# A change to a kernel

A Trainium2 kernel in Tile. Each change is traced through the code before it is run; then its result is given, and at the end why.

## The inputs

From the reference program:

~~~python
D_MODEL = 1024
BATCH = 1
SEQ = 256
DEPTH = 2
PLE_DIM = 256
ROPE_THETA = 500000.0
NORM_EPS = 1e-6
Q_BLOCK = 128
DA_HEADS = 4
DA_DQK = 64
DA_DV = 2 * DA_DQK
DA_ROT = DA_DQK // 4
SSD_HEADS = 8
SSD_HEADDIM = 64
SSD_DINNER = SSD_HEADS * SSD_HEADDIM
SSD_GROUPS = 2
SSD_DSTATE = 128
SSD_CONV = 4
SSD_CHUNK = 128
SSD_CONV_DIM = SSD_DINNER + 2 * SSD_GROUPS * SSD_DSTATE
GLA_HEADS = 4
GLA_DK = 64
GLA_DV = 128
GLA_GATE_RANK = 16
GLA_GATE_NORMALIZER = 16.0
GLA_CHUNK = 64
DA_WIDTH = DA_HEADS * DA_DV
GLA_WIDTH = GLA_HEADS * GLA_DV
MIX_WIDTH = DA_WIDTH + SSD_DINNER + GLA_WIDTH
D_FF = -(-8 * D_MODEL // (3 * 256)) * 256
IN_SIZES = (
    DA_HEADS * 2 * DA_DQK,
    DA_HEADS * 2 * DA_DQK,
    DA_WIDTH,
    SSD_DINNER,
    SSD_CONV_DIM,
    SSD_HEADS,
    GLA_HEADS * GLA_DK,
    GLA_HEADS * GLA_DK,
    GLA_WIDTH,
    GLA_WIDTH,
    GLA_GATE_RANK,
)
IN_COLS = sum(IN_SIZES)
IN_SPLITS = tuple(int(v) for v in np.cumsum(IN_SIZES)[:-1])
DEPTH_2 = 4
def setup_inputs(seed=0):
    out = dict(first_inputs(seed))
    for name, value in second_inputs(seed + 1).items():
        if name != "x":
            out[name + "_2"] = value
    return out
def setup_inputs(seed=0):
    import zlib
    import numpy as np
    out = dict(_drawn_inputs(seed))
    spreads = {}
    factors = {'da_q_norm': 5.793,
     'da_k_norm': 5.641,
     'da_lambda_q1': 4.074,
     'da_lambda_k2': 3.647,
     'da_sub_norm': 5.756,
     'ssd_conv_b': 2.928,
     'ssd_norm': 4.26,
     'gla_b_gate': 8.0,
     'gla_norm': 7.303,
     'ffn_norm': 3.312,
     'norm_gain_2': 7.431,
     'moba_qk_gain_2': 8.0,
     'swa_qk_gain_2': 8.0,
     'swa_sinks_2': 200.0}
    for name, (base, spread) in spreads.items():
        noise = np.random.default_rng([zlib.crc32(name.encode()), seed]).standard_normal(out[name].shape)
        drawn = base * np.exp(spread * noise) if base else spread * noise
        out[name] = __import__('jax').numpy.asarray(drawn.astype(out[name].dtype))
    for name, factor in factors.items():
        out[name] = (out[name] * factor).astype(out[name].dtype)
    return out
~~~

## The kernel

This version passes the check below. Parts that the changes do not touch are left out, as marked.

~~~python
# ... lines 1 to 5 stand in the diff
from concourse import mybir
from concourse._compat import with_exitstack
F32 = mybir.dt.float32
F32R = mybir.dt.float32r
BF16 = mybir.dt.bfloat16
I32 = mybir.dt.int32
AF = mybir.ActivationFunctionType
OP = mybir.AluOpType
AX = mybir.AxisListType
PSUM = bass.MemoryType.PSUM
S = 256
D = 1024
FF = 2816
TW = 2048
# ... lines 20 to 23 left out
KINDS = ("sb", "moba", "swa", "sb")
KIND_J = (0, 0, 0, 1)
# ... lines 26 to 32 left out
    for mp in range(FF // 256):
# ... lines 34 to 43 left out
def out_tiles(key, src, i, nk, rows=None):
    out = []
    for half in range(2):
# ... lines 47 to 53 left out
def tile_specs():
    sp = []
    for i in range(2):
        key = f"a{i}"
# ... lines 58 to 70 left out
    for i in range(4):
        key, kind, j = f"b{i}", KINDS[i], KIND_J[i]
# ... lines 73 to 139 left out
def pack(inp):
    inp = {k: np.asarray(v) for k, v in inp.items()}
    specs = tile_specs()
    ws = np.empty((len(specs), 128, TW), np.float32)
    for n, (_, src, i, blocks) in enumerate(specs):
# ... lines 145 to 150 left out
    ada = np.ascontiguousarray(
# ... lines 152 to 155 left out
    def col(key, v):
        o, n = COLS[key]
        cols[:, o:o + n] = np.asarray(v).reshape(n, 128).T
# ... lines 159 to 192 left out
class Net:
    def __init__(self, ctx, tc, A):
        self.tc, self.nc, self.A = tc, tc.nc, A
        nc = self.nc
        self.const = ctx.enter_context(tc.tile_pool(name="const", bufs=1))
        self.raw = ctx.enter_context(tc.tile_pool(name="raw", bufs=3))
        self.spl = ctx.enter_context(tc.tile_pool(name="spl", bufs=4))
        self.araw = ctx.enter_context(tc.tile_pool(name="araw", bufs=2))
        self.act = ctx.enter_context(tc.tile_pool(name="act", bufs=1))
        self.wk = ctx.enter_context(tc.tile_pool(name="wk", bufs=2))
        self.ps = {k: ctx.enter_context(tc.tile_pool(name=k, bufs=n, space=PSUM))
                   for k, n in (("st", 1), ("mm", 3), ("sp", 3), ("pt", 1))}
        self.tid = {k: n for n, (k, _, _, _) in enumerate(tile_specs())}
# ... lines 206 to 211 left out
            nc.sync.dma_start(self.x[m], A["xt"][:, 2 * m:2 * m + 2, :])
        nc.sync.dma_start(self.cols, A["cols"])
        nc.sync.dma_start(self.cf, A["cf"])
# ... lines 215 to 220 stand in the diff
        self.load_rows(self.r2, 2 * NROW1)
    def col(self, key, j=0, n=1):
        o, w = COLS[key]
        return self.cols[:, o + j:o + j + n]
# ... lines 225 to 227 left out
    def row(self, key, j=0, n=None):
        o, w = ROWS[key]
        t, o = (self.r2, o - 2 * NROW1) if o >= 2 * NROW1 else (self.r1, o % NROW1)
        return t[:, o + j:o + j + (w if n is None else n)]
    def slot(self, shape, name, tags, dtype=F32):
        n = self.turn.get(name, 0)
        self.turn[name] = n + 1
        return self.act.tile(shape, dtype, tag=tags[n % len(tags)], name=name)
    def c(self, key):
        o, w = CF[key]
        return self.cf[:, o:o + w]
    def b(self, key):
        o, w = CB[key]
        return self.cb[:, o:o + w]
    def t(self, shape, name, dtype=F32, bufs=None, pool=None):
        kw = {} if bufs is None else {"bufs": bufs}
# ... lines 244 to 250 stand in the diff
        parts = []
        for h in range(2):
            wh = self.spl.tile([128, TW // 2], F32R, tag="wh", name="wh")
            wl = self.spl.tile([128, TW // 2], F32R, tag="wl", name="wl")
            src = raw[:, h * (TW // 2):(h + 1) * (TW // 2)]
            if dve:
                nc.vector.tensor_copy(wh, src)
            else:
# ... lines 259 to 264 stand in the diff
        return get
    def mm3(self, out, a, b, start, stop, **kw):
# ... lines 267 to 273 stand in the diff
    def rsqrt(self, ss, n, mean, name):
        v = self.nc.vector
        w = self.t([128, 4, n], name, bufs=2)
        m, h, y, q = w[:, 0], w[:, 1], w[:, 2], w[:, 3]
        v.tensor_scalar(m, ss, mean, EPS, op0=OP.mult, op1=OP.add)
        v.tensor_scalar(y.bitcast(I32), m.bitcast(I32), -0.5, 1597463007.0, op0=OP.mult, op1=OP.add)
        v.tensor_scalar(h, m, -0.5, None, op0=OP.mult)
        for _ in range(3):
            if n <= 2:
# ... lines 283 to 285 left out
                for c in cs:
                    v.scalar_tensor_tensor(y[:, c], q[:, c], 1.5, y[:, c], op0=OP.add, op1=OP.mult)
            else:
                v.tensor_tensor(q, y, y, op=OP.mult)
                v.tensor_tensor(q, q, h, op=OP.mult)
                v.scalar_tensor_tensor(y, q, 1.5, y, op0=OP.add, op1=OP.mult)
        return y
    def stat(self, m, c):
        nc = self.nc
        if m == 0 and c == 0:
            self.ss = self.bank("st")
        sq = self.t([128, S], "sqc", bufs=2)
        nc.scalar.activation(sq, self.x[m][:, c], AF.Square)
        for t in range(2):
# ... lines 300 to 312 stand in the diff
            lo = self.t([128, 2, S], f"al{m}", F32R, pool=self.act)
            out += [(hi[:, c], lo[:, c]) for c in range(2)]
        later = []
        for k, (hi, lo) in enumerate(out):
            if k % 2 == 0:
                pair = self.slot([128, 2, S], "ntmp", ("hh10", "hl10", "hh9", "hl9"))
            tmp = pair[:, k % 2]
            nc.vector.scalar_tensor_tensor(tmp, self.x[k // 2][:, k % 2], gain[:, k:k + 1], rb, op0=OP.mult, op1=OP.mult)
            if shift is None:
                nc.scalar.activation(hi, tmp, AF.Copy)
            else:
                nc.scalar.activation(hi, tmp, AF.Identity, bias=shift[:, k:k + 1])
            later.append((hi, lo, tmp, k))
        for hi, lo, tmp, k in later:
            if shift is None:
                nc.vector.tensor_sub(lo, tmp, hi.bitcast(F32))
# ... lines 329 to 337 stand in the diff
            hi = self.t([128, 2, S], f"ah{m}", F32R, pool=self.act)
            lo = self.t([128, 2, S], f"al{m}", F32R, pool=self.act)
# ... lines 340 to 346 stand in the diff
            k = 2 * m + c
            if gate is None:
                nc.vector.tensor_add(x[:, c], x[:, c], ps[:, c])
# ... lines 350 to 395 stand in the diff
            hs += [(hi[:, c], lo[:, c]) for c in range(2)]
# ... lines 397 to 413 stand in the diff
        c = self.A["c"]
        nc.gpsimd.dma_start(self.ca, bass.AP(tensor=c.tensor, offset=c.offset, ap=[[0, 128], [1, D]]))
        nc.scalar.activation(self.ca, self.ca, AF.Silu)
        self.mods = [self.const.tile([128, 48], F32, name=f"mod{i}") for i in range(4)]
        self.ada_n = 0
    def ada_step(self, n=1):
        nc = self.nc
        for _ in range(n):
            i, j = divmod(self.ada_n, 48)
            if i == 4:
                return
            self.ada_n += 1
            raw = self.araw.tile([128, D], F32, tag="araw", name="araw")
            nc.sync.dma_start(raw, self.A["ada"][48 * i + j])
            with self.tc.issue_after(self.last):
                nc.vector.scalar_tensor_tensor(raw, raw, 1.0, self.ca, op0=OP.mult, op1=OP.mult,
                                               accum_out=self.mods[i][:, j:j + 1])
    def ada(self, i):
        nc = self.nc
        self.ada_step(max(0, 48 * (i + 1) - self.ada_n))
        mod = self.mods[i]
        nc.vector.tensor_add(mod, mod, self.col(("ada_b", i), 0, 48))
        res = {}
        for n, nm in enumerate(("sh1", "sc1", "g1", "sh2", "sc2", "g2")):
            res[nm] = mod[:, 8 * n:8 * n + 8]
        for h, nm in enumerate(("sc1", "sc2")):
            g = self.t([128, 8], f"gain{i}{h}", pool=self.const)
            nc.vector.scalar_tensor_tensor(g, res[nm], 1.0, self.col(("norm_gain", i, h), 0, 8),
                                           op0=OP.add, op1=OP.mult)
            res[nm] = g
        return res
    def qzero(self):
        self.qz = []
        for j in range(2):
            q = self.const.tile([128, 2, 2, S], F32, name=f"qz{j}")
# ... lines 449 to 457 stand in the diff
    def av(self, yp, c, s, v, j, a):
        mm = self.nc.tensor.matmul
        o = yp[64 * s:64 * s + 64, c]
        mm(o, v[:, 0, j * 64:j * 64 + 64], a[:, 0:256], start=True, stop=False, skip_group_check=True)
        mm(o[:, 128:256], v[:, 1, j * 64:j * 64 + 64], a[:, 256:384], start=False, stop=True, skip_group_check=True)
    def put_y(self, g, ps):
        hi = self.t([128, 2, S], f"hh{g}", F32R, pool=self.act)
# ... lines 465 to 506 stand in the diff
        ident, mask = self.b("ident"), self.b("mlt")
        yp = self.c2(self.bank("st"))
        for c in range(2):
            for s in range(2):
                zp = self.bank("sp")
                z0, z1, z = zp[:, 0:256], zp[:, 256:384], zp[:, 0:384]
                kw = dict(skip_group_check=True)
                mm(z0, kt[:, c, 0:128], q[:, c, s], start=True, stop=False, **kw)
                mm(z1, kt[:, c, 128:256], q[:, c, s, 128:256], start=False, stop=False, **kw)
                mm(z0[:, 0:128], ident, mask, start=False, stop=False, **kw)
                mm(z1, ident, mask, start=False, stop=True, **kw)
                e = self.t([128, 384], "sbe", bufs=4)
                nc.scalar.activation(e, z, AF.Abs)
                nc.scalar.activation(e, e, AF.Exp, scale=-1.0)
                nc.scalar.activation(e, e, AF.Ln, bias=1.0)
                sp = e
                nc.vector.scalar_tensor_tensor(sp, z, 0.0, e, op0=OP.max, op1=OP.add)
# ... lines 524 to 530 left out
    def rot_tables(self, key, name):
# ... lines 532 to 536 left out
        for n in range(2):
            g1 = self.row((name,), 64 * n, 32)[:, None, :].to_broadcast([128, 2, 32])
            g2 = self.row((name,), 64 * n + 32, 32)[:, None, :].to_broadcast([128, 2, 32])
            nc.vector.tensor_mul(ta[:, n, :, 0:32], cos, g1)
            nc.vector.tensor_mul(ta[:, n, :, 32:64], cos, g2)
            nc.vector.scalar_tensor_tensor(tb[:, n, :, 0:32], sin, -1.0, g2, op0=OP.mult, op1=OP.mult)
            nc.vector.tensor_mul(tb[:, n, :, 32:64], sin, g1)
        return ta, tb
    def head_stats(self, ps, ss, n):
# ... lines 546 to 565 stand in the diff
            tmp = self.slot(shape, "rx", ("hh6", "hl6"))
            rr = r[:, n * w:(n + 1) * w][:, :, None].to_broadcast([128, w, 64])
            nf = nt.rearrange("p t h d -> p (t h) d")
            v.tensor_mul(nf, nf, rr)
            ta, tb = (x[:, which][:, :, None, :] for x in tabs)
            half = [128, 2, nh, 32]
            v.tensor_mul(o, nt, ta.to_broadcast(shape))
            v.tensor_mul(tmp[:, :, :, 0:32], nt[:, :, :, 32:64], tb[:, :, :, 0:32].to_broadcast(half))
            v.tensor_mul(tmp[:, :, :, 32:64], nt[:, :, :, 0:32], tb[:, :, :, 32:64].to_broadcast(half))
            v.tensor_add(o, o, tmp)
            out.append(o)
        return out
    def flip(self, o, npair):
        ps = self.bank("pt")
        pv = ps[:, 0:npair * 256].rearrange("p (c s) -> p c s", s=S)
        for t in range(2):
            for c in range(npair):
                self.nc.tensor.transpose(pv[:, c, t * 128:(t + 1) * 128],
                                         o[:, t, 2 * c:2 * c + 2].rearrange("p h d -> p (h d)"), self.c("ident"))
        return pv
    def soft_heads(self, g, q, kt, v, own_kv, sinks=None):
        nc, mm = self.nc, self.nc.tensor.matmul
        ident, mask = self.b("ident"), self.b("mqk")
        kw = dict(skip_group_check=True)
        yp = self.c2(self.bank("st"))
        for c in range(2):
            for s in range(2):
# ... lines 593 to 607 left out
                else:
                    sink, nsink = sinks
                    nc.vector.scalar_tensor_tensor(nm, mx, -0.125, nsink[:, hd:hd + 1].to_broadcast([128, 2]),
                                                   op0=OP.mult, op1=OP.min)
                e = self.t([128, 384], "sbe", bufs=4)
                nc.scalar.activation(e[:, 0:128], sp[:, 0:128], AF.Exp, scale=0.125, bias=nm[:, 0:1],
                                     accum_out=sm[:, 0:1])
                nc.scalar.activation(e[:, 128:384], sp[:, 128:384], AF.Exp, scale=0.125, bias=nm[:, 1:2],
                                     accum_out=sm[:, 1:2])
                if sinks is not None:
                    es = self.t([128, 2], "ses", bufs=4)
                    nc.scalar.activation(es, nm, AF.Exp, bias=sink[:, hd:hd + 1])
# ... lines 620 to 624 left out
                pt = self.bank("pt")
                for n in range(3):
                    nc.tensor.transpose(pt[:, 128 * n:128 * n + 128], p[:, 128 * n:128 * n + 128], self.c("ident"))
                a = self.t([128, 384], "att", bufs=3)
# ... lines 629 to 643 stand in the diff
        def flip(x):
            o, v = x
            q = self.put_q(self.flip(o[0], 2), 2)
            kt = self.slot([128, 2, S], "kt", ("hh7", "hl7"))
# ... lines 648 to 682 stand in the diff
        nc.gpsimd.dma_start(w, self.A["pos"])
        pf = self.const.tile([128, 2], F32, name="posf")
# ... lines 685 to 690 left out
        c2 = float(np.float32(round((2 * math.pi - c1) * 2 ** 19) / 2 ** 19))
        c3 = 2 * math.pi - c1 - c2
        big = 12582912.0
        for s in (16384.0, 1.0):
            v.tensor_scalar(k, ang, 1.0 / (2 * math.pi * s), big, op0=OP.mult, op1=OP.add)
            v.tensor_scalar(k, k, big, None, op0=OP.subtract)
            for cc in (c1, c2, c3):
                v.scalar_tensor_tensor(ang, k, -cc * s, ang, op0=OP.mult, op1=OP.add)
        v.tensor_scalar(ang, ang, -3.1415925, 3.1415925, op0=OP.max, op1=OP.min)
        nc.scalar.activation(k, ang, AF.Abs)
        v.tensor_scalar(k, k, -1.0, math.pi / 2, op0=OP.mult, op1=OP.add)
        nc.scalar.activation(self.sinp, ang, AF.Sin)
        nc.scalar.activation(self.cosp, k, AF.Sin)
    def tm512(self, key, a):
        ps = [self.bank() for _ in range(2)]
        for h in range(2):
            wt = self.w(*key, h)
# ... lines 708 to 717 left out
    def put_chunks(self, m, cs, ts, ps, gain=None):
        nc = self.nc
        hi, lo = (x[:, cs, ts] for x in self.y_pair(m))
# ... lines 721 to 742 left out
        nc.scalar.activation(e, e, AF.Exp, scale=-1.0)
        nc.scalar.activation(e, e, AF.Ln, bias=1.0)
        return e
    def ssd(self, i, xc, zs, sm):
        nc, v, mm = self.nc, self.nc.vector, self.nc.tensor.matmul
        ident = self.c("ident")
        kw = dict(skip_group_check=True)
# ... lines 750 to 779 left out
        pb = self.bank("sp")
# ... lines 781 to 792 left out
        for t in range(2):
            ts = slice(t * 128, (t + 1) * 128)
            py = self.bank("st")
            for g in range(2):
# ... lines 797 to 799 left out
                md = self.t([128, 4, 128], "sg", bufs=3)
# ... lines 801 to 829 left out
            gain = self.row(("ssd_norm", i))
# ... lines 831 to 833 left out
            pt = self.bank("pt")
# ... lines 835 to 882 left out
    def da_flip(self, o, hp):
        pv = self.bank("sp").rearrange("p (c s) -> p c s", c=2)
# ... lines 885 to 890 left out
    def da_heads(self, hp, q, kt, vv, nlam, gsub):
        nc, v, mm = self.nc, self.nc.vector, self.nc.tensor.matmul
        ident, mask = self.b("ident"), self.b("mqk")
        kw = dict(skip_group_check=True)
        yp = self.bank("st").rearrange("p (t h d) -> p t h d", t=2, h=2)
        for c in range(2):
# ... lines 897 to 899 left out
            for s in range(2):
# ... lines 901 to 905 left out
                two = slice(2 * s, 2 * s + 2)
# ... lines 907 to 920 left out
            pt = self.bank("pt")
            for n in range(3):
                nc.tensor.transpose(pt[:, 128 * n:128 * n + 128], d[:, 128 * n:128 * n + 128], self.c("ident"))
# ... lines 924 to 937 left out
        pt = self.c2(self.bank("pt"))
        for t in range(2):
            for c in range(2):
                nc.tensor.transpose(pt[:, c, t * 128:(t + 1) * 128], y[:, 2 * t + c], self.c("ident"))
        self.put_chunks(hp, slice(0, 2), slice(0, S), pt, gsub)
    def gla_gates(self, i, sm):
        nc, v, mm = self.nc, self.nc.vector, self.nc.tensor.matmul
# ... lines 945 to 947 left out
        for t in range(2):
            mm(pl[0:16, 128 * t:128 * t + 128], sm[:, t, 8:24], self.c("ident"), start=True, stop=True,
               skip_group_check=True)
        lr = self.t([16, S], "lrt", bufs=1)
        nc.scalar.activation(lr, pl[0:16, 0:256], AF.Copy)
        pg = self.c2(self.bank("sp"))
# ... lines 954 to 961 left out
        nc.scalar.activation(l, l, AF.Exp, scale=-1.0)
        nc.scalar.activation(l, l, AF.Ln, bias=1.0)
# ... lines 964 to 968 left out
    def gla(self, i, pq, pk, cum, vv, gs):
        nc, v, mm = self.nc, self.nc.vector, self.nc.tensor.matmul
        kw = dict(skip_group_check=True)
        ident = self.c("ident")
# ... lines 973 to 977 left out
        nc.scalar.activation(e, cum, AF.Exp, scale=1.0 / 16)
        v.scalar_tensor_tensor(qd, pq, 0.125, e, op0=OP.mult, op1=OP.mult)
# ... lines 980 to 983 left out
        nc.scalar.activation(ki, cum, AF.Exp, scale=-1.0 / 16)
        v.tensor_mul(ki, pk, ki)
        last = c4(cum)[:, :, 63:64]
        dec = self.t([128, 8, 1], "gdec", bufs=1)
        nc.scalar.activation(dec, last, AF.Exp, scale=1.0 / 16)
        v.tensor_sub(c4(ke), last.to_broadcast([128, 8, 64]), c4(cum))
        nc.scalar.activation(ke, ke, AF.Exp, scale=1.0 / 16)
# ... lines 991 to 995 left out
        kt = self.slot([128, 2, S], "gkt", ("hl10",))
# ... lines 997 to 1015 left out
        for t in range(2):
# ... lines 1017 to 1033 left out
            v.tensor_reduce(ss, sq, axis=AX.X, op=OP.add)
            r = self.rsqrt(ss, 4, 1.0 / 128, "nr4")
            y = self.t([128, 4, 128], "sg", bufs=3)
# ... lines 1037 to 1039 left out
            pt = self.bank("pt").rearrange("p (c s) -> p c s", c=4)
            for h in range(4):
                nc.tensor.transpose(pt[:, h], y[:, h], ident)
            for m in range(2):
                self.put_chunks(4 + m, slice(0, 2), ts, pt[:, 2 * m:2 * m + 2], self.col(("gla_norm", i)))
    def first_setup(self):
        nc = self.nc
        self.angles()
        self.gst = []
        for j in range(6):
# ... lines 1050 to 1072 stand in the diff
        sw = self.t([128, 192], "smw", bufs=1)
        nc.gpsimd.dma_start(sw, self.A["wsm"][i].rearrange("p k c -> p (k c)"))
        sh, sl = (self.t([128, 192], n, F32R, bufs=1) for n in ("smh", "sml"))
# ... lines 1076 to 1081 left out
        self.tm(psm, lambda o, n: (sh[:, o:o + n], sl[:, o:o + n]), a, 24)
# ... lines 1083 to 1085 left out
        for nm in ("z", "gg"):
            ps = self.tm512((key, nm), a)
            for t in range(2):
                o = self.t([128, 512], f"fb{nm}{t}", bufs=1)
                nc.scalar.activation(o, ps[t], AF.Silu)
                gates.append(o)
        pk = self.pin_exp()
# ... lines 1093 to 1101 left out
        pq, pkk = self.c2(self.bank()), self.c2(self.bank())
# ... lines 1103 to 1111 left out
        ok = self.da_rotate(self.tm512((key, "k"), a), 1, (ta, tb))
        kts = []
        for hp in range(2):
            kt = self.slot([128, 2, S], "dkt", ("hl6", "hl7"))
            v.tensor_copy(kt, self.da_flip(ok, hp))
            kts.append(kt)
        pv = self.tm512((key, "v"), a)
# ... lines 1119 to 1125 left out
    def ple_p(self, i, key):
        nc = self.nc
        p = self.t([128, 2, S], "sq", bufs=1)
        nc.gpsimd.dma_start(p, self.A["pt"][i])
        ph, pl = (self.t([128, 2, S], n, F32R, bufs=1) for n in ("gv0", "gv1"))
        self.split(ph, pl, p)
        wt = self.w(key, "pp")
        self.pps = []
        for m in range(4):
            ps = self.c2(self.bank("mm" if m % 2 else "sp"))
            for kk in range(2):
                for c in range(2):
                    self.mm3(ps[:, c], wt(kk * 1024 + 256 * m + 128 * c, 128), (ph[:, kk], pl[:, kk]),
                             start=(kk == 0 and c == 0), stop=(kk == 1), skip_group_check=True)
            o = self.t([128, 2, S], ("fbz0", "fbz1", "fbgg0", "fbgg1")[m], bufs=1)
            nc.scalar.activation(o, ps, AF.Copy)
            self.pps.append(o)
# ... lines 1143 to 1165 stand in the diff
        n.block2(i)
    for m in range(4):
        tc.nc.sync.dma_start(out[:, 2 * m:2 * m + 2], n.x[m])
def kernel(**inputs):
    import concourse.bacc as bacc
    from concourse.bass_utils import run_bass_kernel_spmd
# ... lines 1172 to 1174 left out
    for name in _ARGS:
        a = np.ascontiguousarray(packed[name])
        arrays[f"in_{name}_dram"] = a
        A[name] = nc.dram_tensor(f"in_{name}_dram", a.shape, mybir.dt.from_np(a.dtype), kind="ExternalInput").ap()
    out = nc.dram_tensor("out_0_dram", (128, 8, S), F32, kind="ExternalOutput").ap()
# ... lines 1180 to 1184 left out
~~~

## The check

Each version is built for the chip and then run in the instruction-level simulator with its race detector on. The run must end, and the outputs must be finite and agree with the reference within bounds. A version can fail by a data race, a semaphore race, a deadlock, NaN or inf, wrong values, a read of memory that it has not written, or a refusal by the build. The simulator fills memory that was never written with NaN and refuses most reads of bytes that still belong to an earlier tile. Tile gives a tile its slot at its first write; tiles of one tag take their slots in the order in which the code first writes them, while other ready work may be reordered; a deadlock over slots is found when the kernel is built.

## Change 1, to the kernel above

~~~diff
--- before.py
+++ after.py
@@ -1,5 +1,5 @@
 import math
-from contextlib import ExitStack, contextmanager
+from contextlib import ExitStack, nullcontext
 import numpy as np
 import concourse.bass as bass
 import concourse.tile as tile
@@ -215,6 +215,7 @@
         self.ones = self.const.tile([128, 128], F32, name="ones")
         nc.vector.memset(self.ones, 1.0)
         self.turn = {}
+        self.todo, self.nxt = [], None
     def rest(self):
         nc, A = self.nc, self.A
         nc.scalar.dma_start(self.cb, A["cb"])
@@ -244,7 +245,7 @@
         return (pool or self.wk).tile(shape, dtype, tag=name, name=name, **kw)
     def bank(self, tag="mm"):
         return self.ps[tag].tile([128, 512], F32, tag=tag, name=tag)
-    def w(self, *key, dve=False):
+    def w(self, *key, dve=False, shift=None):
         nc = self.nc
         raw = self.raw.tile([128, TW], F32, tag="raw", name="raw")
         nc.sync.dma_start(raw, self.A["ws"][self.tid[key]])
@@ -259,6 +260,11 @@
                 nc.scalar.activation(wh, src, AF.Copy)
             self.last = nc.vector.tensor_sub(wl, src, wh.bitcast(F32)).ins
             parts.append((wh, wl))
+        if shift is not None:
+            s, acc = shift
+            nc.vector.tensor_scalar(acc, raw[:, 0:S], s[:, 0:1], None, op0=OP.mult)
+            for k in range(1, 8):
+                nc.vector.scalar_tensor_tensor(acc, raw[:, S * k:S * k + S], s[:, k:k + 1], acc, op0=OP.mult, op1=OP.add)
         def get(o, n):
             h, o = divmod(o, TW // 2)
             return parts[h][0][:, o:o + n], parts[h][1][:, o:o + n]
@@ -267,7 +273,7 @@
         mm = self.nc.tensor.matmul
         mm(out, a[0], b[0], start=start, stop=False, **kw)
         mm(out, a[0], b[1], start=False, stop=False, **kw)
-        mm(out, a[1], b[0], start=False, stop=stop, **kw)
+        return mm(out, a[1], b[0], start=False, stop=stop, **kw).ins
     def split(self, hi, lo, src):
         self.nc.scalar.activation(hi, src, AF.Copy)
         self.last = self.nc.vector.tensor_sub(lo, src, hi.bitcast(F32)).ins
@@ -300,13 +306,21 @@
             nc.tensor.matmul(self.ss[:, t:t + 1], sq[:, t * 128:(t + 1) * 128], self.ones[:, 0:1],
                              start=(m == 0 and c == 0 and t == 0), stop=(m == 3 and c == 1),
                              skip_group_check=True)
-    def normed(self, gain, shift=None, fill=None):
-        nc = self.nc
+    def stats(self, behind=None):
+        with self.tc.issue_after(behind) if behind is not None else nullcontext():
+            for m in self.todo:
+                for c in range(2):
+                    self.stat(m, c)
+        self.todo = []
+    def spread(self):
         y = self.rsqrt(self.ss[:, 0:2], 2, 1.0 / D, "nrm")
         rb = self.ss[:, 256:512]
         for t in range(2):
-            nc.tensor.matmul(rb[:, t * 128:(t + 1) * 128], y[:, t:t + 1].to_broadcast([128, 128]), self.c("ident"),
-                             start=True, stop=True)
+            self.nc.tensor.matmul(rb[:, t * 128:(t + 1) * 128], y[:, t:t + 1].to_broadcast([128, 128]),
+                                  self.c("ident"), start=True, stop=True)
+        return y, rb
+    def normed(self, rb, gain, shift=None):
+        nc = self.nc
         out = []
         for m in range(4):
             hi = self.t([128, 2, S], f"ah{m}", F32R, pool=self.act)
@@ -329,9 +343,57 @@
             else:
                 nc.vector.scalar_tensor_tensor(lo, tmp, shift[:, k:k + 1], hi.bitcast(F32),
                                                op0=OP.add, op1=OP.subtract)
-        if fill is not None:
-            fill()
         return out
+    def scale(self, m):
+        nc = self.nc
+        gain, first = self.nxt
+        if m == 0:
+            self.pre = []
+        hi, lo = (self.act.tile([128, 2, S], F32R, tag=f"{n}{first + m}", name=f"u{n}") for n in ("hh", "hl"))
+        for c in range(2):
+            g = gain[:, 2 * m + c:2 * m + c + 1]
+            nc.scalar.activation(hi[:, c], self.x[m][:, c], AF.Copy, scale=g)
+            nc.vector.scalar_tensor_tensor(lo[:, c], self.x[m][:, c], g, hi[:, c].bitcast(F32),
+                                           op0=OP.mult, op1=OP.subtract)
+            self.pre.append((hi[:, c], lo[:, c]))
+    def ahead(self, keys, gain, shift=None, tokens=False, banks=("mm", "mm"), dve=False):
+        nc, mm = self.nc, self.nc.tensor.matmul
+        u = self.pre
+        acc = None if shift is None else self.t([128, 2, S], "sg", bufs=3)
+        ws = [self.w(*k, dve=dve, shift=None if shift is None else (shift, acc[:, n])) for n, k in enumerate(keys)]
+        ps = [self.c2(self.bank(b)) for b in banks]
+        make = self.tm_jobs if tokens else self.fm_jobs
+        def part(n, ks):
+            jobs = make(ps[n], ws[n], u, S) if tokens else make(ps[n], ws[n], u)
+            return self.mm3s([j for j in jobs if j[0] in ks], True, 7 in ks)
+        last = part(0, range(4))
+        self.stats(last)
+        last = part(1, range(4))
+        with self.tc.issue_after(last):
+            y, rb = self.spread()
+        part(0, range(4, 8))
+        part(1, range(4, 8))
+        h = self.normed(rb, gain, shift)
+        rbs = self.t([128, S], "sqc", bufs=2)
+        nc.scalar.activation(rbs, rb, AF.Copy)
+        bias = None
+        if shift is not None:
+            pb = self.bank("pt")
+            if tokens:
+                for n in range(2):
+                    mm(pb[:, S * n:S * n + S], self.ones, acc[:, n], start=True, stop=True, skip_group_check=True)
+                bias = self.slot([128, 2, S], "brow", ("hh8",))
+                nc.scalar.activation(bias, self.c2(pb), AF.Copy)
+            else:
+                for n in range(2):
+                    for c in range(2):
+                        mm(pb[:, 2 * n + c:2 * n + c + 1], acc[:, n, 128 * c:128 * c + 128], self.ones[:, 0:1],
+                           start=True, stop=True, skip_group_check=True)
+                bias = self.t([128, 4], "bcol")
+                nc.vector.tensor_copy(bias, pb[:, 0:4])
+        return h, ps, y, rbs, bias
+    def times(self, out, ps, rb):
+        self.nc.vector.tensor_mul(out, ps, rb[:, None, :].to_broadcast([128, 2, S]))
     def plain(self):
         out = []
         for m in range(4):
@@ -340,7 +402,7 @@
             self.split(hi, lo, self.x[m])
             out += [(hi[:, c], lo[:, c]) for c in range(2)]
         return out
-    def add_x(self, m, ps, gate, stat=True):
+    def add_x(self, m, ps, gate):
         nc = self.nc
         x = self.x[m]
         for c in range(2):
@@ -350,46 +412,54 @@
             else:
                 nc.vector.scalar_tensor_tensor(x[:, c], ps[:, c], gate[:, k:k + 1], x[:, c],
                                                op0=OP.mult, op1=OP.add)
-            if stat:
-                self.stat(m, c)
-    def mm3s(self, jobs, late, **kw):
+        self.todo.append(m)
+    def mm3s(self, jobs, late, final=True):
         mm = self.nc.tensor.matmul
-        n = len(jobs)
-        seq = []
-        for out, a, b, s, lo_b in jobs:
-            seq.append((out, a[0], b[0], s))
-            late_one = (out, a[0], b[1], False) if lo_b else (out, a[1], b[0], False)
-            other = (out, a[1], b[0], False) if lo_b else (out, a[0], b[1], False)
-            if late:
-                seq.append(other)
-            else:
-                seq += [late_one, other]
-        if late:
-            for out, a, b, s, lo_b in jobs:
-                seq.append((out, a[0], b[1], False) if lo_b else (out, a[1], b[0], False))
+        seq, end = [], []
+        for k, out, a, b, s, lo_b in jobs:
+            one, two = (out, a[0], b[1], False), (out, a[1], b[0], False)
+            if not lo_b:
+                one, two = two, one
+            seq += [(out, a[0], b[0], s), two]
+            (end if late else seq).append(one)
+        seq += end
         for q, (out, x, y, s) in enumerate(seq):
-            mm(out, x, y, start=s, stop=(q == len(seq) - 1), skip_group_check=True)
-    def fm(self, ps, wt, a, base=0, nk=8, late=False):
-        self.mm3s([(ps[:, c], wt(base + 256 * k + 128 * c, 128), a[k], k == 0 and c == 0, True)
-                   for k in range(nk) for c in range(2)], late)
+            r = mm(out, x, y, start=s, stop=(final and q == len(seq) - 1), skip_group_check=True)
+        return r.ins
+    def fm_jobs(self, ps, wt, a, base=0):
+        return [(k, ps[:, c], wt(base + 256 * k + 128 * c, 128), a[k], k == 0 and c == 0, True)
+                for k in range(8) for c in range(2)]
+    def tm_jobs(self, ps, wt, a, n):
+        return [(k, ps[:, t], tuple(x[:, t * 128:(t + 1) * 128] for x in a[k]), wt(n * k, n), k == 0 and t == 0, False)
+                for k in range(8) for t in range(2)]
+    def fm(self, ps, wt, a, base=0, late=False):
+        return self.mm3s(self.fm_jobs(ps, wt, a, base), late)
     def tm(self, ps, wt, a, n, late=False):
-        self.mm3s([(ps[:, t], tuple(x[:, t * 128:(t + 1) * 128] for x in a[k]), wt(n * k, n), k == 0 and t == 0, False)
-                   for k in range(8) for t in range(2)], late)
+        return self.mm3s(self.tm_jobs(ps, wt, a, n), late)
     def pin_exp(self):
         return self.tc.keep_in_program_order(
             self.nc.scalar.preload_act_table_set("natural_log_exp_and_others"))
-    def ffn(self, key, f, gate, stat):
-        nc = self.nc
+    def ffn(self, key, gate, gain, shift=None, f=None, nxt=None):
+        nc, v = self.nc, self.nc.vector
         hs = []
         for mp in range(11):
-            wg, wu = self.w(key, "g", mp), self.w(key, "u", mp)
-            pg = self.bank("sp").rearrange("p (c s) -> p c s", c=2)
-            pu = self.bank().rearrange("p (c s) -> p c s", c=2)
-            self.fm(pg, wg, f, late=(mp == 0))
-            self.fm(pu, wu, f, late=(mp == 0))
-            sg = self.t([128, 2, S], "sg", bufs=3)
-            nc.scalar.activation(sg, pg, AF.Silu)
-            nc.vector.tensor_mul(sg, pu, sg)
+            if mp == 0 and f is None:
+                f, (pg, pu), _, rb, bias = self.ahead([(key, "g", 0), (key, "u", 0)], gain, shift, banks=("sp", "mm"))
+                sg, tu = (self.t([128, 2, S], "sg", bufs=3) for _ in range(2))
+                self.times(sg, pg, rb)
+                self.times(tu, pu, rb)
+                for c in range(2):
+                    nc.scalar.activation(sg[:, c], sg[:, c], AF.Silu, bias=bias[:, c:c + 1])
+                for c in range(2):
+                    v.scalar_tensor_tensor(sg[:, c], tu[:, c], bias[:, 2 + c:3 + c], sg[:, c], op0=OP.add, op1=OP.mult)
+            else:
+                wg, wu = self.w(key, "g", mp), self.w(key, "u", mp)
+                pg, pu = self.c2(self.bank("sp")), self.c2(self.bank())
+                self.fm(pg, wg, f, late=(mp < 2))
+                self.fm(pu, wu, f, late=(mp < 2))
+                sg = self.t([128, 2, S], "sg", bufs=3)
+                nc.scalar.activation(sg, pg, AF.Silu)
+                v.tensor_mul(sg, pu, sg)
             hi = self.t([128, 2, S], f"hh{mp}", F32R, pool=self.act)
             lo = self.t([128, 2, S], f"hl{mp}", F32R, pool=self.act)
             self.split(hi, lo, sg)
@@ -397,17 +467,25 @@
             self.ada_step(2)
         wt = None
         for mp in range(4):
-            ps = self.bank("mm" if mp == 1 else "sp").rearrange("p (c s) -> p c s", c=2)
+            ps = self.c2(self.bank("mm" if mp == 1 else "sp"))
             for k in range(22):
                 b = mp * 22 + k
                 if b % 8 == 0:
                     wt = self.w(key, "d", b // 8)
-                if b % 11 == 5:
-                    self.ada_step(2)
+                if b % 11 == 5 and mp < 3:
+                    self.ada_step(3)
                 for c in range(2):
-                    self.mm3(ps[:, c], wt(256 * (b % 8) + 128 * c, 128), hs[k], start=(k == 0 and c == 0),
-                             stop=(k == 21), skip_group_check=True)
-            self.add_x(mp, ps, gate, stat)
+                    last = self.mm3(ps[:, c], wt(256 * (b % 8) + 128 * c, 128), hs[k], start=(k == 0 and c == 0),
+                                    stop=(k == 21), skip_group_check=True)
+                if k == 11 and nxt is not None:
+                    self.stats(last)
+                    if mp == 3:
+                        nxt()
+                        for m in range(3):
+                            self.scale(m)
+            self.add_x(mp, ps, gate)
+        if nxt is not None:
+            self.scale(3)
     def ada_start(self):
         nc = self.nc
         self.ca = self.const.tile([128, D], F32, name="ca")
@@ -449,9 +527,17 @@
             self.nc.gpsimd.memset(q, 0.0)
             self.qz.append(q)
         self.qn = 0
-    def put_q(self, ps, n, scale=1.0):
+    def put_q(self, ps, n, scale=1.0, bias=None):
         q = self.qz[self.qn % 2]
         self.qn += 1
+        if bias is not None:
+            b8 = self.t([128, 2], "b8")
+            self.nc.vector.tensor_scalar(b8, bias, scale, None, op0=OP.mult)
+            for c in range(n):
+                self.nc.scalar.activation(q[0:64, c, 0], ps[0:64, c], AF.Identity, scale=scale, bias=b8[0:64, c:c + 1])
+                self.nc.vector.tensor_scalar(q[64:128, c, 1], ps[64:128, c], bias[64:128, c:c + 1], scale,
+                                             op0=OP.add, op1=OP.mult)
+            return q
         self.nc.scalar.activation(q[0:64, 0:n, 0], ps[0:64], AF.Copy, scale=scale)
         self.nc.vector.tensor_scalar(q[64:128, 0:n, 1], ps[64:128], scale, None, op0=OP.mult)
         return q
@@ -465,42 +551,62 @@
         lo = self.t([128, 2, S], f"hl{g}", F32R, pool=self.act)
         self.split(hi, lo, ps)
         return [(hi[:, c], lo[:, c]) for c in range(2)]
-    def out_proj(self, key, ys, gate, order):
+    def out_proj(self, key, ys, gate, order, ahead=True):
         for half in range(2):
             acc = [self.c2(self.bank()) for _ in range(2)]
             for n, t in enumerate(order):
                 wt = self.w(key, "o", half, t)
-                for kk in range(4):
-                    for m in range(4):
-                        self.mm3(acc[m // 2][:, m % 2], wt(kk * 512 + 128 * m, 128), ys(4 * t + kk),
-                                 start=(n == 0 and kk == 0 and m % 2 == 0), stop=(n == len(order) - 1 and kk == 3),
-                                 skip_group_check=True)
+                end = n == len(order) - 1
+                at = [(kk, m) for kk in range(4) for m in range(4)]
+                if half and end:
+                    at.sort(key=lambda x: (x[1] // 2, x[0]))
+                for kk, m in at:
+                    last = self.mm3(acc[m // 2][:, m % 2], wt(kk * 512 + 128 * m, 128), ys(4 * t + kk),
+                                    start=(n == 0 and kk == 0 and m % 2 == 0), stop=(end and kk == 3),
+                                    skip_group_check=True)
+                if half and n == 0:
+                    self.stats(last)
+                    if ahead:
+                        self.scale(0)
+                        self.scale(1)
             for m in range(2):
                 self.add_x(2 * half + m, acc[m], gate)
+                if half and ahead:
+                    self.scale(2 + m)
     def c2(self, ps):
         return ps.rearrange("p (c s) -> p c s", c=2)
     def groups(self, key, proj, flip, heads, gate):
         ys = []
-        with ExitStack() as ctx:
-            cur = flip(proj(0))
-            for g in range(4):
-                ys += heads(g, *cur)
-                if g < 3:
-                    cur = flip(proj(g + 1))
-            self.out_proj(key, lambda k: ys[k], gate, (0, 1))
-    def sb(self, key, h, gate):
-        nc = self.nc
+        cur = flip(proj(0))
+        for g in range(4):
+            ys += heads(g, *cur)
+            if g < 3:
+                cur = flip(proj(g + 1))
+        self.out_proj(key, lambda k: ys[k], gate, (0, 1))
+    def sb(self, key, gain, shift, gate):
+        nc, v = self.nc, self.nc.vector
+        h, (pq0, pk0), _, rb, bias = self.ahead([(key, "q", 0), (key, "k", 0)], gain, shift, dve=True)
+        self.pin_exp()
         def proj(g):
-            pq, pk, pv = (self.c2(self.bank()) for _ in range(3))
-            self.fm(pq, self.w(key, "q", g, dve=True), h, late=(g == 0))
-            q = self.put_q(pq, 2, 0.125)
-            self.fm(pk, self.w(key, "k", g, dve=True), h, late=(g == 0))
             kt = self.slot([128, 2, S], "kt", ("hh7", "hl7"))
-            nc.vector.tensor_copy(kt, pk)
-            self.tm(pv, self.w(key, "v", g, dve=True), h, 256)
-            v = self.slot([128, 2, S], "vt", ("hh8", "hl8"))
-            nc.vector.tensor_copy(v, pv)
-            return q, kt, v
+            if g == 0:
+                tq = self.t([128, 2, S], "sg", bufs=3)
+                self.times(tq, pq0, rb)
+                q = self.put_q(tq, 2, 0.125, bias[:, 0:2])
+                self.times(kt, pk0, rb)
+                for c in range(2):
+                    v.tensor_scalar(kt[:, c], kt[:, c], bias[:, 2 + c:3 + c], None, op0=OP.add)
+            else:
+                pq, pk = (self.c2(self.bank()) for _ in range(2))
+                self.fm(pq, self.w(key, "q", g, dve=True), h)
+                q = self.put_q(pq, 2, 0.125)
+                self.fm(pk, self.w(key, "k", g, dve=True), h)
+                v.tensor_copy(kt, pk)
+            pv = self.c2(self.bank())
+            self.tm(pv, self.w(key, "v", g, dve=True), h, 256, late=(g == 0))
+            vt = self.slot([128, 2, S], "vt", ("hh8", "hl8"))
+            v.tensor_copy(vt, pv)
+            return q, kt, vt
         self.groups(key, proj, lambda x: x, self.sb_heads, gate)
     def sb_heads(self, g, q, kt, v):
         nc, mm = self.nc, self.nc.tensor.matmul
@@ -546,20 +652,25 @@
         sq = self.slot([128, n * 64], "hsq", ("hh9", "hl9"))
         self.nc.scalar.activation(sq, ps, AF.Square)
         self.nc.vector.tensor_reduce(ss, sq.rearrange("p (h d) -> p h d", d=64), axis=AX.X, op=OP.add)
-    def rotate(self, parts, tabs, nh):
+    def rotate(self, parts, tabs, nh, y=None):
         v = self.nc.vector
         w = 2 * nh
         nw = len(parts) * w
         ss = self.t([128, nw], f"hss{nw}")
         nts = []
-        for n, (ps, _) in enumerate(parts):
+        for n, (ps, _, bias) in enumerate(parts):
             nt = self.slot([128, 2, nh, 64], "rn", ("hh4", "hl4"))
-            self.nc.scalar.activation(nt.rearrange("p t h d -> p t (h d)"), ps, AF.Copy)
+            nf = nt.rearrange("p t h d -> p t (h d)")
+            if y is None:
+                self.nc.scalar.activation(nf, ps, AF.Copy)
+            else:
+                for t in range(2):
+                    v.scalar_tensor_tensor(nf[:, t], ps[:, t], y[:, t:t + 1], bias, op0=OP.mult, op1=OP.add)
             self.head_stats(nt.rearrange("p t h d -> p (t h d)"), ss[:, n * w:(n + 1) * w], w)
             nts.append(nt)
         r = self.rsqrt(ss, nw, 1.0 / 64, f"hr{nw}")
         out = []
-        for n, (ps, which) in enumerate(parts):
+        for n, (ps, which, _) in enumerate(parts):
             shape = [128, 2, nh, 64]
             nt = nts[n]
             o = self.slot(shape, "ro", ("hh5", "hl5"))
@@ -629,15 +740,21 @@
                 nc.scalar.activation(a, pt[:, 0:384], AF.Copy)
                 self.av(yp, c, s, v, 2 * c + s if own_kv else s, a)
         return self.put_y(g, yp)
-    def moba(self, key, h, gate):
-        nc = self.nc
+    def moba(self, key, gain, shift, gate):
+        nc = self.nc
+        h, first, y0, _, bias = self.ahead([(key, "q", 0), (key, "k", 0)], gain, shift, tokens=True)
+        self.pin_exp()
         tabs = self.rot_tables(key, "moba")
         def proj(g):
-            pq, pk, pv = (self.c2(self.bank()) for _ in range(3))
-            self.tm(pq, self.w(key, "q", g), h, 256, late=(g == 0))
-            self.tm(pk, self.w(key, "k", g), h, 256, late=(g == 0))
-            o = self.rotate([(pq, 0), (pk, 1)], tabs, 4)
-            self.tm(pv, self.w(key, "v", g), h, 256)
+            if g == 0:
+                o = self.rotate([(first[n], n, bias[:, n]) for n in range(2)], tabs, 4, y0)
+            else:
+                pq, pk = (self.c2(self.bank()) for _ in range(2))
+                self.tm(pq, self.w(key, "q", g), h, 256)
+                self.tm(pk, self.w(key, "k", g), h, 256)
+                o = self.rotate([(pq, 0, None), (pk, 1, None)], tabs, 4)
+            pv = self.c2(self.bank())
+            self.tm(pv, self.w(key, "v", g), h, 256, late=(g == 0))
             v = self.slot([128, 2, S], "vt", ("hh8", "hl8"))
             nc.scalar.activation(v, pv, AF.Copy)
             return o, v
@@ -648,35 +765,38 @@
             nc.vector.tensor_copy(kt, self.flip(o[1], 2))
             return q, kt, v, True
         self.groups(key, proj, flip, self.soft_heads, gate)
-    def swa(self, key, h, gate):
-        nc = self.nc
+    def swa(self, key, gain, shift, gate):
+        nc, v = self.nc, self.nc.vector
+        h, (pkv, pq0), y0, _, bias = self.ahead([(key, "kv"), (key, "q", 0)], gain, shift, tokens=True)
+        self.pin_exp()
         tabs = self.rot_tables(key, "swa")
         sink = self.row(("sinks",))
         nsink = self.t([128, 16], "nsink", bufs=1, pool=self.const)
-        nc.vector.tensor_scalar(nsink, sink, -1.0, None, op0=OP.mult)
-        pkv = self.c2(self.bank())
-        self.tm(pkv, self.w(key, "kv"), h, 256, late=True)
-        v = self.slot([128, 2, 128], "swv", ("hh8",))
-        nc.scalar.activation(v, pkv[:, :, 128:256], AF.Copy)
-        ok = self.rotate([(pkv[:, :, 0:128], 1)], tabs, 2)
+        v.tensor_scalar(nsink, sink, -1.0, None, op0=OP.mult)
+        vt = self.slot([128, 2, 128], "swv", ("hh10",))
+        for t in range(2):
+            v.scalar_tensor_tensor(vt[:, t], pkv[:, t, 128:256], y0[:, t:t + 1], bias[:, 0, 128:256],
+                                   op0=OP.mult, op1=OP.add)
+        ok = self.rotate([(pkv[:, :, 0:128], 1, bias[:, 0, 0:128])], tabs, 2, y0)
         kt = self.slot([128, S], "swk", ("hh7",))
-        nc.vector.tensor_copy(kt, self.flip(ok[0], 1)[:, 0])
+        v.tensor_copy(kt, self.flip(ok[0], 1)[:, 0])
         def proj(g):
+            if g == 0:
+                return self.rotate([(pq0, 0, bias[:, 1])], tabs, 4, y0)
             pq = self.c2(self.bank())
-            self.tm(pq, self.w(key, "q", g), h, 256, late=(g == 0))
-            return self.rotate([(pq, 0)], tabs, 4)
+            self.tm(pq, self.w(key, "q", g), h, 256, late=(g == 1))
+            return self.rotate([(pq, 0, None)], tabs, 4)
         def flip(o):
-            return self.put_q(self.flip(o[0], 2), 2), kt, v, False, (sink, nsink)
+            return self.put_q(self.flip(o[0], 2), 2), kt, vt, False, (sink, nsink)
         self.groups(key, proj, flip, self.soft_heads, gate)
+    def set2(self, i):
+        self.md = self.ada(i)
+        self.nxt = self.md["sc1"], 0
     def block2(self, i):
-        nc = self.nc
-        key, kind = f"b{i}", KINDS[i]
-        md = self.ada(i)
-        h = self.normed(md["sc1"], md["sh1"])
-        self.pin_exp()
-        getattr(self, kind)(key, h, md["g1"])
-        f = self.normed(md["sc2"], md["sh2"])
-        self.ffn(key, f, md["g2"], i < 3)
+        key, md = f"b{i}", self.md
+        self.nxt = md["sc2"], 4
+        getattr(self, KINDS[i])(key, md["sc1"], md["sh1"], md["g1"])
+        self.ffn(key, md["g2"], md["sc2"], md["sh2"], nxt=(lambda: self.set2(i + 1)) if i < 3 else None)
     def angles(self):
         nc, v = self.nc, self.nc.vector
         w = self.const.tile([128, 2], I32, name="pos")
@@ -1050,23 +1170,31 @@
             g = self.const.tile([128, 256], F32, name=f"gst{j}")
             nc.gpsimd.memset(g, 0.0)
             self.gst.append(g)
+    def set1(self, i):
+        self.nxt = self.col(("attn_norm", i), 0, 8), 0
     def block1(self, i):
-        nc, v = self.nc, self.nc.vector
         key = f"a{i}"
         self.yt = {}
-        a = self.normed(self.col(("attn_norm", i), 0, 8))
-        self.mix(i, key, a)
+        self.mix(i, key)
         ys = [(hi[:, c], lo[:, c]) for hi, lo in (self.yt[m] for m in range(6)) for c in range(2)]
-        self.out_proj(key, lambda k: ys[k], None, (1, 2, 0))
-        f = self.normed(self.col(("ffn_norm", i), 0, 8), None, lambda: self.ple_p(i, key))
-        self.ffn(key, f, None, False)
+        self.out_proj(key, lambda k: ys[k], None, (1, 2, 0), False)
+        self.stats()
+        gain = self.col(("ffn_norm", i), 0, 8)
+        f = self.normed(self.spread()[1], gain)
+        self.ple_p(i, key)
+        self.ffn(key, None, gain, f=f)
         self.ple(i, key)
-    def mix(self, i, key, a):
+    def mix(self, i, key):
         nc, v = self.nc, self.nc.vector
+        a, first, _, rb, _ = self.ahead([(key, "x", m) for m in range(2)], self.col(("attn_norm", i), 0, 8))
         xc = []
         for m in range(4):
-            ps = self.c2(self.bank())
-            self.fm(ps, self.w(key, "x", m), a, late=(m == 0))
+            if m < 2:
+                ps = self.t([128, 2, S], "sg", bufs=3)
+                self.times(ps, first[m], rb)
+            else:
+                ps = self.c2(self.bank())
+                self.fm(ps, self.w(key, "x", m), a, late=(m == 2))
             xc.append(self.conv(i, m, ps))
         self.r1 = self.t([128, NROW1], "r1", pool=self.const)
         self.load_rows(self.r1, i * NROW1)
@@ -1143,23 +1271,31 @@
     def ple(self, i, key):
         nc, v = self.nc, self.nc.vector
         a = self.plain()
+        self.todo = []
+        if i == 0:
+            self.set1(1)
+        else:
+            self.set2(0)
         for m in range(4):
-            ps = self.c2(self.bank())
-            self.fm(ps, self.w(key, "pg", m), a, late=(m == 0))
+            ps = self.c2(self.bank("sp" if m % 2 else "mm"))
+            last = self.fm(ps, self.w(key, "pg", m), a, late=(m == 0))
+            self.stats(last)
             g = self.t([128, 2, S], "sg", bufs=3)
             nc.scalar.activation(g, ps, AF.Tanh, scale=0.5)
             v.scalar_tensor_tensor(g, g, 1.0, self.pps[m], op0=OP.add, op1=OP.mult)
             for c in range(2):
                 v.scalar_tensor_tensor(self.x[m][:, c], g[:, c], 0.5, self.x[m][:, c], op0=OP.mult, op1=OP.add)
-                self.stat(m, c)
+            self.todo.append(m)
+            self.scale(m)
 _ARGS = ("ws", "ada", "wsm", "wg2", "cols", "rows", "cf", "cb", "xt", "pt", "pos", "c")
 @with_exitstack
 def kernel_body(ctx: ExitStack, tc: tile.TileContext, A, out):
     n = Net(ctx, tc, A)
     tc.nc.scalar.preload_act_table_set("silu_and_others")
+    n.set1(0)
     for m in range(4):
-        for c in range(2):
-            n.stat(m, c)
+        n.scale(m)
+        n.todo.append(m)
     for i in range(2):
         n.block1(i)
     for i in range(4):
~~~

### Trace

1. Inventory, in the diff's order.
- Imports: `contextmanager` out, `nullcontext` in. `__init__` adds `todo` and `nxt`.
- `w(shift=)`: eight DVE ops from `raw` into `acc`. `mm3` now returns its last instruction.
- `spread` and `normed(rb, ...)` split the old `normed`; `stats` gathers the `stat` calls, bank `st`, tag `sqc`.
- `scale`: tags `hh/hl{first+m}`, list `pre`. `ahead`: two projection banks, `pt`, tags `sg`, `sqc`, `bcol`, `brow` (hh8). `times`: DVE multiply.
- `add_x` appends to `todo`; `mm3s` takes 6-tuples; `fm_jobs` and `tm_jobs` are new.
- `ffn`: mp 0 through `ahead`, stats at k 11, `scale` near the end.
- `put_q(bias)`, `out_proj` order and scales, `sb`/`moba`/`swa` first projections, `rotate(y)`, `swv` to hh10.
- `set1`, `set2`, `block1`, `mix`, `ple` and `kernel_body` rewired.

2. Is the algebra right? The old operand was r·g·x + shift. `ahead` multiplies W by g·x, and r is applied later. Feature-major: `times` uses `rb[:, None, :]`, where rb[p,s] = y[s], because `y[:, t:t+1].to_broadcast` against `ident` gives y[n] on every row. Token-major: `ps[:, t]*y[:, t:t+1] + bias`, with y per token on the partition. Both match.

3. Is the shift term right? `acc` = Σk raw[:, 256k:256k+256]·s[:, k]. `fm_jobs` reads 256k+128c and `tm_jobs` reads `wt(n * k, n)` with n = 256, so the chunking agrees. `ones`ᵀ·acc gives the column sum on all 128 rows (brow, [128,256] per n). acc[:, n, 128c:+128]ᵀ·ones[:, 0:1] gives a [128,1] column at 2n+c. The consumers read columns 0:2 for q or gate and 2:4 for k or up. These agree.

4. `start=True` four times in one `pt` bank: each clears the bank's bits, not its data, as the Trainium skill's PSUM page states. No later matmul accumulates there, so the earlier columns survive.

5. Are the partial groups sound? Part 0, ks 0..3: the first job (k 0, c 0) has start True. Job c 1 starts False on cleared bits and overwrites. ks 4..7 carry no start and add. The hi·lo cross terms end each part. `ps[0]` and `ps[1]` are separate banks. Between the two parts come stat matmuls in `st`, another bank. With `late`, `one` is a[0]·b[1] when lo_b is set, otherwise a[1]·b[0]: the same three products as before.

6. Statistics by hand. Start: todo = [0,1,2,3], and the first `ahead` runs all of them, with a new `st` bank at m 0. block1 `out_proj`: after half 0 it is [0,1], summed at half 1 n 0; then [2,3] are summed by `self.stats()`. `ffn` with nxt None leaves [0..3]; `ple` resets it. In `ple`, m 1 sums x0 and m 3 sums x2; [3] is left for the next `ahead`. block2 `ffn`: mp 1, 2, 3 at k 11 sum x0, x1, x2; x3 follows in the next `ahead`. Each x is counted once, after its update. No `bank("st")` by a head falls between opening and `spread`, since heads end before half 1.

7. `spread` puts rb at columns 256:512 of the same bank with start True. The bits go but the sums remain, and no stat follows before a fresh bank. y is computed first because the matmul reads it.

8. Do the scaled tiles collide? `scale` at mp 3 k 11 takes hh0..hh2, which held hs[0..5]; their last readers are k 0..5 of mp 3, already written. `scale(3)` comes after k 21, and hh3 held hs[6,7]. In attention `out_proj`, first = 4: hh4..hh7 held rn, ro, rx, kt, all dead after heads(3); ys live in hh0..hh3. The next `ahead` reads hh4..7 before mp 4 rewrites hh4. For first = 0, put_y(0) writes hh0 only after `ahead`. No wait cycle forms.

9. Which gain? block2 sets `nxt` to (sc2, 4) only after `pre` was made with sc1. Its `out_proj` uses sc2, matching `ffn`'s arguments. `set2(i+1)` then installs sc1 of the next block before scale(0). Block 3 passes None. For set2(3), 192 ada steps are needed; `ada` itself tops up any shortfall.

10. `brow` in hh8 against `vt` in hh8: in moba the last bias read is in `rotate`, ahead of the `vt` write. In swa bias is also read in proj(0), so a long-lived value in hh8 would be safe; `swv` moved to hh10. In the printed code hh10's other users are `ntmp` (done inside `ahead`) and mp 10 of `ffn` (later). `hsq` takes hh9/hl9. Clear.

11. Pools. `sg` has three slots: in `ffn`, acc, sg and tu fill them; mp 1 waits for acc, last read by the bias matmuls, already issued. `spl`: two `w` calls take 4 wh and 4 wl of 4, freed after ks 4..7, and no third `w` comes before. `mm`: two banks plus pv make 3 of 3. `sqc`: `rbs` is read before the next stats, with two slots. `nrm` y is read in proj(0), before the next rsqrt of that tag. conv's own tags are left out.

12. Operand rules. `times` has one PSUM input. `put_q` halves start at 64 for data, scalar and output alike; b8 = bias·0.125 pairs with scale 0.125, and the DVE form (x+b)·0.125 is equal. `activation(..., AF.Copy, scale=g)` takes a [128,1] scale. The ScalarE page allows pointer scales; whether the builder takes one with Copy is not printed, as Copy gets special operand handling. That remains the open point. F32R tiles are written by ACT and DVE as F32R, as in `split`.

13. `issue_after(last)` binds only TensorE instructions, and `last` is always traced earlier, so the edges point forward. DVE and ACT work inside is free. `nullcontext` covers the None case.

14. Left-out callers: `tm512` could use `mm3s` or `fm(nk=)`, and `contextmanager` could be used in lines not shown. Nothing printed does. `tm(psm, lambda, a, 24)` fits the new `tm_jobs`.

15. Weighing: no printed line yields a fault. The riskiest new access is `scale` writing hh0..hh2 inside the down projection; it is closed by `if k == 11` standing after the k 0..5 reads in mp 3. Residual doubt lies in Copy with a pointer scale and in conv receiving an SBUF `ps`. The forecast is that this version passes.

Verdict before the run: it passes the check (chance of passing: 84 in 100).

### Result

The version passed the check.

## Why change 1 passed

A near version deadlocked:

~~~text
DeadlockException: Deadlock detected!
Tile araw_18863 (needed by I-18864, InstDMACopy from kernel.py::505) is waiting for a slot of tag 'araw' (without tag= or offset=, a tile's tag is its name) of pool 'araw' (bufs=2); all of that tag's slots are held by araw_18732, araw_18735.
Tile rn_17666 (needed by I-17667, InstActivation from kernel.py::665) is waiting for a slot of tag 'hh4' of pool 'act' (bufs=1); all of that tag's slots are held by rn_17428.
Tile hsq_17431 (needed by I-17432, InstActivation from kernel.py::653) is waiting for a slot of tag 'hh9' of pool 'act' (bufs=1); all of that tag's slots are held by swv_17424.
[cut]
~~~

From that version to this one:

~~~diff
--- before.py
+++ after.py
@@ -774,5 +774,5 @@
         nsink = self.t([128, 16], "nsink", bufs=1, pool=self.const)
         v.tensor_scalar(nsink, sink, -1.0, None, op0=OP.mult)
-        vt = self.slot([128, 2, 128], "swv", ("hh9",))
+        vt = self.slot([128, 2, 128], "swv", ("hh10",))
         for t in range(2):
             v.scalar_tensor_tensor(vt[:, t], pkv[:, t, 128:256], y0[:, t:t + 1], bias[:, 0, 128:256],
~~~

The easiest place to break is the slot of `swv`. `vt` is written once, before `proj(0)`, and `self.av(...)` reads it in all four groups, so its slot stays taken until the last group's heads. Pool `act` has `bufs=1`. A tile that those reads depend on, if it is written into that slot in between, waits for readers that themselves need it: a cycle.

`vt = self.slot([128, 2, 128], "swv", ("hh10",))` avoids this. In the printed code hh10 is otherwise used by `ntmp`, finished inside `ahead`, and by `ffn` at mp 10, after attention.

The near version differs only in `("hh9",)`. `head_stats` puts `hsq` in `("hh9", "hl9")`, and `rotate` calls it for the shared key and again for every q. The message shows exactly this: hsq_17431 needs hh9, "held by swv_17424". Without `hsq` there are no head statistics, so no scores and no last read of `swv`. The waits of `rn_17666` and `araw_18863` likely follow from it; the output is cut. The rule (one slot per tag, freed after the last access) comes from the code's `bufs=1` and the message.

On a chip. No chip run of this version is shown, and a pass in the simulator leaves that open.

The trace in hindsight. The forecast was right. Step 10 decided it: it lists hh10's users and puts `hsq` in hh9/hl9, though it never says that `swv` lives through all four groups. Step 15 named the down projection's `scale` as riskiest instead.

Step 10 is false in "a long-lived value in hh8 would be safe": `brow` holds hh8, and `vt`'s own write reads `bias`, as does `proj(0)`, so `swv` there would wait on its own input (not run).

The pass settles, for the checker, the doubts of steps 12, 14 and 15: Copy with a pointer scale, `conv` given an SBUF `ps`, and the left-out callers. Those steps rested on unseen lines or builder behaviour.

To carry over. When a tile read by every iteration is moved to a borrowed tag of a `bufs=1` pool, list each tile written into that tag until its last read, rotating `slot` lists included; one that those reads depend on is a deadlock.
